# A change to a kernel

A Trainium2 kernel in Tile. Each change is traced through the code before it is run; then its result is given, and at the end why.

## The inputs

From the reference program:

~~~python
D_MODEL = 1024
BATCH = 1
SEQ = 1024
DEPTH = 2
N_MIXERS = 2
N_A_LAYERS = (DEPTH + N_MIXERS - 1) // N_MIXERS
N_B_LAYERS = DEPTH // N_MIXERS
D_FF = 4 * D_MODEL
RMS_EPS = 1e-6
ROPE_THETA = 10000.0
N_MOD = 6
D_RNN = 1280
LRU_BLOCKS = 5
LRU_BLOCK = D_RNN // LRU_BLOCKS
CONV_WIDTH = 4
LRU_C = 8.0
N_HEADS = 16
HEAD_DIM = D_MODEL // N_HEADS
KV_DIM = HEAD_DIM
IDX_HEADS = 8
IDX_DIM = 64
TOPK_MAX = 256
Q_BLOCK = 128
B_WIDTHS = (N_HEADS * HEAD_DIM, KV_DIM, KV_DIM, IDX_HEADS * IDX_DIM, IDX_DIM, IDX_HEADS)
B_IN = sum(B_WIDTHS)
B_SPLITS = tuple(int(v) for v in np.cumsum(B_WIDTHS)[:-1])
kernel_name = "hybrid_rglru_dsa_adaln_trunk"
_drawn_inputs = setup_inputs
def setup_inputs(seed: int = 0) -> dict:
    key = jax.random.key(seed)
    ks = iter(jax.random.split(key, 32))
    f32 = jnp.float32
    def nrm(shape, scale):
        return jax.random.normal(next(ks), shape, f32) * scale
    x = nrm((BATCH, SEQ, D_MODEL), 1.0)
    c = nrm((BATCH, D_MODEL), 1.0)
    norm_mix_g = 1.0 + nrm((DEPTH, D_MODEL), 0.02)
    norm_ffn_g = 1.0 + nrm((DEPTH, D_MODEL), 0.02)
    ada_w = nrm((DEPTH, D_MODEL, N_MOD * D_MODEL), D_MODEL ** -0.5)
    ada_b = nrm((DEPTH, N_MOD * D_MODEL), 0.01)
    a_w_in = nrm((N_A_LAYERS, D_MODEL, 2 * D_RNN), D_MODEL ** -0.5)
    a_conv_w = nrm((N_A_LAYERS, CONV_WIDTH, D_RNN), CONV_WIDTH ** -0.5)
    a_conv_b = nrm((N_A_LAYERS, D_RNN), 0.01)
    a_gate_r_w = nrm((N_A_LAYERS, LRU_BLOCKS, LRU_BLOCK, LRU_BLOCK), LRU_BLOCK ** -0.5)
    a_gate_r_b = nrm((N_A_LAYERS, D_RNN), 0.01)
    a_gate_i_w = nrm((N_A_LAYERS, LRU_BLOCKS, LRU_BLOCK, LRU_BLOCK), LRU_BLOCK ** -0.5)
    a_gate_i_b = nrm((N_A_LAYERS, D_RNN), 0.01)
    a_pow = jax.random.uniform(next(ks), (N_A_LAYERS, D_RNN), f32, 0.9, 0.999)
    s = a_pow ** (1.0 / LRU_C)
    a_lambda = jnp.log(s) - jnp.log1p(-s)
    a_w_out = nrm((N_A_LAYERS, D_RNN, D_MODEL), D_RNN ** -0.5)
    b_w_in = nrm((N_B_LAYERS, D_MODEL, B_IN), D_MODEL ** -0.5)
    b_q_norm_g = 1.0 + nrm((N_B_LAYERS, HEAD_DIM), 0.02)
    b_k_norm_g = 1.0 + nrm((N_B_LAYERS, KV_DIM), 0.02)
    b_w_out = nrm((N_B_LAYERS, N_HEADS * HEAD_DIM, D_MODEL), (N_HEADS * HEAD_DIM) ** -0.5)
    ffn_w1 = nrm((DEPTH, D_MODEL, D_FF), D_MODEL ** -0.5)
    ffn_w2 = nrm((DEPTH, D_FF, D_MODEL), D_FF ** -0.5)
    return {"x": x, "c": c, "norm_mix_g": norm_mix_g, "norm_ffn_g": norm_ffn_g,
            "ada_w": ada_w, "ada_b": ada_b, "a_w_in": a_w_in, "a_conv_w": a_conv_w,
            "a_conv_b": a_conv_b, "a_gate_r_w": a_gate_r_w, "a_gate_r_b": a_gate_r_b,
            "a_gate_i_w": a_gate_i_w, "a_gate_i_b": a_gate_i_b, "a_lambda": a_lambda,
            "a_w_out": a_w_out, "b_w_in": b_w_in, "b_q_norm_g": b_q_norm_g,
            "b_k_norm_g": b_k_norm_g, "b_w_out": b_w_out, "ffn_w1": ffn_w1, "ffn_w2": ffn_w2}
def setup_inputs(seed=0):
    import zlib
    import numpy as np
    out = dict(_drawn_inputs(seed))
    spreads = {}
    factors = {'norm_mix_g': 3.127,
     'norm_ffn_g': 3.694,
     'a_conv_b': 3.728,
     'a_gate_r_b': 8.0,
     'a_gate_i_b': 8.0,
     'b_q_norm_g': 24.32,
     'b_k_norm_g': 29.172}
    for name, (base, spread) in spreads.items():
        noise = np.random.default_rng([zlib.crc32(name.encode()), seed]).standard_normal(out[name].shape)
        drawn = base * np.exp(spread * noise) if base else spread * noise
        out[name] = __import__('jax').numpy.asarray(drawn.astype(out[name].dtype))
    for name, factor in factors.items():
        out[name] = (out[name] * factor).astype(out[name].dtype)
    return out
~~~

## The kernel

This version passes the check below. Parts that the changes do not touch are left out, as marked.

~~~python
from contextlib import ExitStack
import numpy as np
import concourse.bass as bass
import concourse.tile as tile
from concourse import mybir
from concourse.masks import make_identity
FT = mybir.dt.float32
FR = mybir.dt.float32r
BF = mybir.dt.bfloat16
AF = mybir.ActivationFunctionType
OP = mybir.AluOpType
AX = mybir.AxisListType
ET = mybir.EngineType
S = 1024
D = 1024
KT = 8
HT = 512
P = 128
# ... lines 19 to 39 left out
class Norm:
    def __init__(self, T, h):
        self.T, self.h = T, h
    def sq(self, kt):
        T, nc = self.T, self.T.nc
        x = T.x[self.h, kt]
        if kt == 0:
            self.acc = T.nlong()
            nc.scalar.activation(self.acc, x, AF.Square)
        else:
            sq = T.nshort()
            nc.scalar.activation(sq, x, AF.Square)
            nc.vector.tensor_tensor(self.acc, self.acc, sq, op=OP.add)
    def sq_all(self):
        for kt in range(KT):
            self.sq(kt)
    def stat(self, sums=None):
        T, nc = self.T, self.T.nc
        if sums is None:
            sums = T.ps()[:, 0:4]
            for c in range(4):
                nc.tensor.matmul(sums[:, c:c + 1], self.acc[:, c * P:(c + 1) * P], T.ones[:, 0:1],
                                 start=True, stop=True)
        r = T.small([P, 4], "rs")
        nc.vector.tensor_scalar(r, sums, 1.0 / D, EPS, op0=OP.mult, op1=OP.add)
        r2 = T.small([P, 4], "rs")
        nc.gpsimd.tensor_tensor(r2, r, T.mhalf[:, 0:4], op=OP.pow)
        self.dg = T.nlong()
        for c in range(4):
# ... lines 69 to 75 stand in the diff
            nc.scalar.copy(self.rstd, ps)
        else:
            self.rstd = ps
    def apply1(self, kt, A, sh, first=False):
        T, nc = self.T, self.T.nc
        t = T.nshort()
        hh, hl = T.tileR(), T.tileR()
        a, b = A[:, kt:kt + 1], sh[:, kt:kt + 1]
        if first:
            nc.gpsimd.tensor_tensor(t, T.x[self.h, kt], self.rstd, op=OP.mult)
            nc.scalar.activation(hh, t, AF.Identity, bias=b, scale=a)
            nc.scalar.activation(t, t, AF.Identity, bias=b, scale=a)
            nc.vector.tensor_tensor(hl, t, hh.bitcast(FT), op=OP.subtract)
        else:
            nc.vector.tensor_tensor(t, T.x[self.h, kt], self.rstd, op=OP.mult)
            nc.vector.tensor_scalar(t, t, a, b, op0=OP.mult, op1=OP.add)
            nc.scalar.copy(hh, t)
            nc.gpsimd.tensor_tensor(hl, t, hh.bitcast(FT), op=OP.subtract)
        return hh, hl
    def apply(self, A, sh):
        return [self.apply1(kt, A, sh) for kt in range(KT)]
class FFN:
    NP = FF // 256
    def __init__(self, T, l, g2, hx, tail):
        self.T, self.l, self.g2, self.hx, self.tail = T, l, g2, hx, tail
        self.W1, self.W2, self.H = {}, {}, {}
    def load1(self, p):
        T, w1 = self.T, self.T.i["ffn_w1"]
        self.W1[p] = [T.weights(w1[self.l, q * 512:(q + 1) * 512, p * 256:(p + 1) * 256]
                                .rearrange("(k p) c -> p k c", p=P), [4, 256]) for q in range(2)]
    def load2(self, p, c):
        T, w2 = self.T, self.T.i["ffn_w2"]
        self.W2[p, c] = T.weights(w2[self.l, 2 * p * P:(2 * p + 2) * P, c * 512:(c + 1) * 512]
                                  .rearrange("(j p) c -> p j c", p=P), [2, 512])
    def f1(self, p, h, square="dve", mid={}):
        T, nc = self.T, self.T.nc
        pd = T.pd()
        for kt in range(KT):
            if kt in mid:
                mid[kt]()
            wh, wl = self.W1[p][kt // 4]
            for j in range(2):
                s = slice(j * P, (j + 1) * P)
                T.mm3(pd[:, j], (wh[:, kt % 4, s], wl[:, kt % 4, s]), self.hx[h][kt], kt == 0, kt == KT - 1)
        for j in range(2):
            r = T.tmp("r")
            nc.scalar.activation(r, pd[:, j], AF.Relu)
            if square == "dve":
                nc.vector.tensor_tensor(r, r, r, op=OP.mult)
            else:
                nc.scalar.activation(r, r, AF.Square)
            qh, ql = T.hidR(), T.hidR()
            nc.scalar.copy(qh, r)
            nc.gpsimd.tensor_tensor(ql, r, qh.bitcast(FT), op=OP.subtract)
            self.H[p, h, j] = (qh, ql)
            T.pump()
    def f2(self, ps_, h, m0=0, m1=KT, load=False):
        T, nc = self.T, self.T.nc
        kk = [(p, j) for p in ps_ for j in range(2)]
        for m in range(m0, m1):
# ... lines 136 to 138 left out
            ps = T.ps()
            s = slice(m % 4 * P, (m % 4 + 1) * P)
            for k, (p, j) in enumerate(kk):
                wh, wl = self.W2[p, m // 4]
                T.mm3(ps, (wh[:, j, s], wl[:, j, s]), self.H[p, h, j], k == 0, k == len(kk) - 1)
            xt = T.x[h, m]
            nc.vector.scalar_tensor_tensor(xt, ps, self.g2[:, m:m + 1], xt, op0=OP.mult, op1=OP.add)
            if ps_[-1] == self.NP - 1:
                self.tail(h, m)
            T.pump()
    def single(self, h, p0=0, mid={}, done=0):
        NP = self.NP
        for p in range(p0, min(p0 + 4, NP)):
            if p >= p0 + done:
                self.load1(p)
                self.f1(p, h, "act", mid)
        for p in range(p0, NP, 2):
            self.f2([p, p + 1], h, load=True)
            for q in (p + 4, p + 5):
                if q < NP:
                    self.load1(q)
                    self.f1(q, h, "act", mid)
class Trunk:
    def __init__(self, ctx, tc, ins, out):
# ... lines 163 to 166 left out
        self.const = ctx.enter_context(tc.tile_pool(name="const", bufs=1))
        self.wp = ctx.enter_context(tc.tile_pool(name="wp", bufs=5))
        self.smp = ctx.enter_context(tc.tile_pool(name="smp", bufs=6))
        self.np = ctx.enter_context(tc.tile_pool(name="np", bufs=3))
        self.act = ctx.enter_context(tc.tile_pool(name="act", bufs=54))
        self.psum = ctx.enter_context(tc.tile_pool(name="psum", bufs=8, space=bass.MemoryType.PSUM))
        self.dram = ctx.enter_context(tc.tile_pool(name="dram", bufs=1, space=bass.MemoryType.DRAM))
        self.tp = None
        self.n = 0
        self.x, self.xd = {}, {}
        self.fill = []
        self.fillpe = []
# ... lines 179 to 192 stand in the diff
        return f"{s}{self.n}"
    def ps(self):
        return self.psum.tile([P, 512], FT, name=self.nm("ps"), tag="ps", bufs=4)
    def pd(self):
        return self.psum.tile([P, 2, 512], FT, name=self.nm("pd"), tag="pd", bufs=2)
    def tile(self):
        return self.act.tile([P, HT], FT, name=self.nm("a"), tag="a")
    def tileR(self):
        return self.act.tile([P, HT], FR, name=self.nm("a"), tag="a")
    def tmp(self, s="t"):
        return self.tp.tile([P, HT], FT, name=self.nm(s), tag="t")
    def tmpR(self, s="t"):
        return self.tp.tile([P, HT], FR, name=self.nm(s), tag="t")
# ... lines 206 to 209 left out
    def hidR(self):
        return self.tmpR("hid") if self.layer == 0 or self.hidpool else self.tileR()
    def small(self, shape, tag):
        return self.smp.tile(shape, FT, name=self.nm(tag), tag=tag)
    def pepump(self, n=1):
        for _ in range(n):
            if self.fillpe:
                self.fillpe.pop(0)()
    def mix(self, w=1):
        self.due += w * self.rate
        while self.due >= 1 and self.bg is not None:
            self.due -= 1
            if next(self.bg, self) is self:
                self.bg = None
    def finish(self):
        for _ in self.bg or ():
            pass
        self.bg = None
    def pump(self, n=1):
        for _ in range(n):
            if self.fill:
                self.fill.pop(0)()
    def drain(self):
        while self.fill:
            self.fill.pop(0)()
    def weights(self, srcs, shape):
        nc = self.nc
        raw = self.wp.tile([P] + shape, FT, name=self.nm("raw"), tag="raw", bufs=3)
        if not isinstance(srcs, list):
            srcs = [(Ellipsis, srcs)]
        for idx, src in srcs:
            nc.sync.dma_start(raw if idx is Ellipsis else raw[idx], src)
        wh = self.wp.tile([P] + shape, FR, name=self.nm("wh"), tag="wh")
        wl = self.wp.tile([P] + shape, FR, name=self.nm("wl"), tag="wl")
        nc.scalar.copy(wh, raw)
        self.lo.append(self.lo.pop(0))
        eng = nc.gpsimd if self.lo[-1] else nc.vector
        eng.tensor_tensor(wl, raw, wh.bitcast(FT), op=OP.subtract)
        return wh, wl
    def mm3(self, out, w, x, start, stop):
        pe = self.nc.tensor
        (wh, wl), (xh, xl) = w, x
        pe.matmul(out, wh, xh, start=start, stop=False)
        pe.matmul(out, wh, xl, start=False, stop=False)
        pe.matmul(out, wl, xh, start=False, stop=stop)
# ... lines 255 to 267 left out
        ps = self.ps()
# ... lines 269 to 320 left out
    def ada(self, l, j, gain=None):
        nc = self.nc
        m = self.const.tile([P, KT], FT, name=f"mod{l}{j}")
        self.mod[l, j] = m
        st = {}
        def mac(k):
            if k == 0:
                st["acc"] = [self.tile(), self.tile()]
# ... lines 329 to 338 left out
        def fin():
            t = self.small([P, KT], "adat")
            for c in range(2):
# ... lines 342 to 344 left out
                nc.vector.tensor_reduce(t[:, c * 4:c * 4 + 4], ps.rearrange("p (b k) -> p b k", b=4),
                                        axis=AX.X, op=OP.add)
# ... lines 347 to 357 left out
            tk[t] = pool.tile([P, D], FT, name=self.nm("st"), tag="st")
# ... lines 359 to 362 left out
        for kt in range(KT):
# ... lines 364 to 368 left out
    def startup(self, pool, norm, normb):
        nc, V, A = self.nc, self.nc.vector, self.nc.scalar
# ... lines 371 to 373 left out
            return pool.tile([P, D], FT, name=self.nm("st"), tag="st")
        tk = self.load_x(0, pool)
        self.params()
        ss = self.small([P, 4], "rs")
# ... lines 378 to 382 left out
        norm.bc(keep=self.nlong())
        pd = [self.pd(), self.pd()]
# ... lines 385 to 424 left out
        for kt in range(KT):
# ... lines 426 to 428 left out
        for kt in range(KT):
            h.append(norm.apply1(kt, A0, S0, first=True))
            wh = self.wp.tile([P, 768], FR, name=self.nm("wh"), tag="wh")
            wl = self.wp.tile([P, 768], FR, name=self.nm("wl"), tag="wl")
# ... lines 433 to 442 left out
        ss = self.small([P, 4], "rs")
# ... lines 444 to 448 left out
    def mixer0(self, hx, g1, tail, first, plan):
        nc, V, A, G = self.nc, self.nc.vector, self.nc.scalar, self.nc.gpsimd
# ... lines 451 to 457 left out
        def proj(W, h):
            pd = self.pd()
            pss = [pd[:, 0], pd[:, 1]]
            for kt in range(KT):
                wh, wl = W[kt // 4]
# ... lines 463 to 497 left out
        def lru(u, h):
            rw = [self.i[n][0, u].rearrange("(k p) c -> p k c", p=P) for n in ("a_gate_r_w", "a_gate_i_w")]
            wh, wl = self.weights([((slice(None), q), rw[q]) for q in range(2)], [2, 2, 256])
# ... lines 501 to 536 left out
        def oproj(u, h):
            W = [self.weights(w_out[0, (2 * u + j) * P:(2 * u + j + 1) * P, :], [D]) for j in range(2)]
            for m in range(KT):
                ps = self.ps()
                s = slice(m * P, (m + 1) * P)
                for j in range(2):
                    wh, wl = W[j]
                    self.mm3(ps, (wh[:, s], wl[:, s]), Y[u, h, j], j == 0, j == 1)
                xt = self.x[h, m]
# ... lines 546 to 551 left out
        for k, step in enumerate(plan):
# ... lines 553 to 557 left out
    def l1_consts(self):
# ... lines 559 to 562 left out
        self.qtab = [pool.tile([P, 8, 64], FT, name=f"qtab{k}") for k in range(2)]
# ... lines 564 to 568 left out
        self.rstd_b = pool.tile([P, HT], FT, name="rstd_b")
# ... lines 570 to 599 left out
        def second_half():
            for k in self.K:
                k.append(self.tileR())
            ktabs(1, load_base())
        self.second_half = second_half
# ... lines 605 to 608 left out
    def rope(self, x, C, Sn, n):
        V, G = self.nc.vector, self.nc.gpsimd
        s = self.tile()[:, 0:n * 64].rearrange("p (n d) -> p n d", d=64)
        V.tensor_tensor(s[:, :, 0:32], x[:, :, 32:64], Sn[:, :, 0:32], op=OP.mult)
        V.tensor_tensor(s[:, :, 32:64], x[:, :, 0:32], Sn[:, :, 32:64], op=OP.mult)
        G.tensor_tensor(x, x, C, op=OP.mult)
        V.tensor_tensor(x, x, s, op=OP.add)
        return x
    def proj_tok(self, hx, t, W, n):
        ps = self.ps()
        s = slice((t % 4) * P, (t % 4 + 1) * P)
        pe = self.nc.tensor
        for kt in range(KT):
            hh, hl = hx[kt]
            wh, wl = W[kt // 2]
            a, b = wh[:, kt % 2, 0:n], wl[:, kt % 2, 0:n]
            pe.matmul(ps[:, 0:n], hh[:, s], a, start=kt == 0, stop=False)
            pe.matmul(ps[:, 0:n], hh[:, s], b, start=False, stop=False)
            pe.matmul(ps[:, 0:n], hl[:, s], a, start=False, stop=kt == KT - 1)
            yield
        return ps
    def b_cols(self, pieces):
        n = sum(b - a for a, b in pieces)
        W = []
        for q in range(4):
            srcs, o = [], 0
            for a, b in pieces:
                src = self.i["b_w_in"][0, q * 256:(q + 1) * 256, a:b].rearrange("(k p) c -> p k c", p=P)
                srcs.append(((slice(None), slice(None), slice(o, o + b - a)), src))
                o += b - a
            W.append(self.weights(srcs, [2, n]))
        return W, n
    def rstd_cols(self, ss, n, div):
        nc = self.nc
        r = self.small([P, n], "rq")
        nc.vector.tensor_scalar(r, ss, 1.0 / div, EPS, op0=OP.mult, op1=OP.add)
        r2 = self.small([P, n], "rq")
        nc.gpsimd.tensor_tensor(r2, r, self.mhalf[:, 0:n], op=OP.pow)
        return r2
    def split_heads(self, r, nh, parity):
        nc = self.nc
        out = []
        for g in range(nh // 4):
# ... lines 652 to 656 left out
            out.append(z)
        return out
    def turn4(self, z, dst):
        nc = self.nc
        ps = self.ps()
        for b in range(4):
            nc.tensor.transpose(ps.bitcast(FR)[:, b * P:(b + 1) * P], z[:, b * P:(b + 1) * P], self.identR)
        if isinstance(dst, list):
            for b in range(4):
                nc.scalar.copy(dst[b], ps[:, b * P:(b + 1) * P])
        else:
            nc.scalar.copy(dst, ps)
    def kv_steps(self, h, hx):
        nc, V, A, G = self.nc, self.nc.vector, self.nc.scalar, self.nc.gpsimd
        W = []
        def step(t):
            if not W:
                W.extend(self.b_cols([(1024, 1280), (1664, 1736)]))
            ps = yield from self.proj_tok(hx, t, *W)
            A.copy(self.Vt[:, t, 0:64], ps[:, 64:128])
            V.tensor_tensor(self.Vt[:, t, 64:128], ps[:, 64:128], self.Vt[:, t, 0:64].bitcast(FT), op=OP.subtract)
            V.tensor_scalar(self.wi[:, t], ps[:, 320:328], 8.0 ** -0.5 * 0.125, None, op0=OP.mult)
            if t >= 2:
                self.qi[t] = self.tile()
                A.copy(self.qi[t][:, 0:128], ps[:, 128:256])
            kk = self.smp.tile([P, 2, 64], FT, name=self.nm("kk"), tag="kk", bufs=2)
            ss = self.small([P, 1], "ss")
            A.activation(kk[:, 0], ps[:, 0:64], AF.Square, accum_out=ss)
            rs = self.rstd_cols(ss, 1, 64)
            A.copy(kk[:, 1], ps[:, 256:320])
            A.activation(kk[:, 0], ps[:, 0:64], AF.Identity, scale=rs)
            r = self.rope(kk, self.ktab[0, h][:, t % 4], self.ktab[1, h][:, t % 4], 2)
            z = self.tileR()
            zv = z.rearrange("p (l e u d) -> p l e u d", l=2, e=2, u=2)
            for u in range(2):
                A.copy(zv[:, 0, :, u], r)
                G.tensor_tensor(zv[:, 1, :, u], r, zv[:, 0, :, u].bitcast(FT), op=OP.subtract)
            dst = [k[t // 4][:, (t % 4) * P:(t % 4 + 1) * P] for k in self.K]
            return [lambda: self.turn4(z, dst)]
        return [lambda t=t: step(t) for t in range(4 * h, 4 * h + 4)]
    def qi_steps(self, h, hx):
        A = self.nc.scalar
        W = []
        def step(t):
            if not W:
                W.extend(self.b_cols([(1280, 1664)]))
            ps = yield from self.proj_tok(hx, t, *W)
            A.copy(self.qi[t][:, 128:512], ps[:, 0:384])
            Ci = self.ktab[0, h][:, t % 4, 1:2].to_broadcast([P, 8, 64])
            Si = self.ktab[1, h][:, t % 4, 1:2].to_broadcast([P, 8, 64])
            r = self.rope(self.qi[t].rearrange("p (n d) -> p n d", d=64), Ci, Si, 8)
            zs = self.split_heads(r, 8, False)
# ... lines 709 to 739 stand in the diff
        def step(hd):
            if hd == 0:
                self.sc[t] = self.scp.tile([P, L], FT, name=f"sc{t}")
            sc = self.sc[t]
            q = self.qiT[t][hd // 4][:, (hd % 4) * P:(hd % 4 + 1) * P]
            ps = self.ps2(L)
            for c0 in range(0, L, 512):
                n = min(512, L - c0)
                nc.tensor.matmul(ps[:, c0:c0 + n], q, self.K[1][c0 // 512][:, 0:n], start=True, stop=False)
                nc.tensor.matmul(ps[:, c0:c0 + n], q, self.K[3][c0 // 512][:, 0:n], start=False, stop=True)
            w = self.wi[:, t, hd:hd + 1]
            if hd == 0:
                V.tensor_scalar(sc, ps[:, 0:L], 0.0, w, op0=OP.max, op1=OP.mult)
            else:
                for c0 in range(0, L, 512):
                    n = min(512, L - c0)
                    r = self.tmp("ir")
                    A.activation(r[:, 0:n], ps[:, c0:c0 + n], AF.Relu)
                    V.scalar_tensor_tensor(sc[:, c0:c0 + n], r[:, 0:n], w, sc[:, c0:c0 + n], op0=OP.mult, op1=OP.add)
            if hd == 7:
                nc.gpsimd.affine_select(sc[:, t * P:L], sc[:, t * P:L], pattern=[[-1, P]], base=0,
                                        channel_multiplier=1, compare_op=OP.is_ge, fill=DEAD)
        return [lambda hd=hd: step(hd) for hd in range(8)]
    def ps2(self, L):
        return self.ps() if L <= 512 else self.pd().rearrange("p a b -> p (a b)")
    def topk_steps(self, t):
        nc, V = self.nc, self.nc.vector
        sc = self.sc[t]
        L = (t + 1) * P
        self.mask[t] = sc
        def step():
            m8 = self.small([P, 8], "m8")
            V.max(m8, sc)
            V.match_replace(sc, m8, sc, FLAG)
# ... lines 774 to 780 stand in the diff
        self.OT = [(self.tileR(), self.tileR()) for _ in range(KT)]
        st = {}
        wide = h == 1
        slots = 10 if wide else 8
        step = 1 if wide else 2
        heads = [(u, i) for u in units for i in range(0, 4, step)]
        def qk(u, i0):
            t, g, p = u
            L = (t + 1) * P
            mk = self.mask[t]
            if i0 == 0 and before:
                before(u)
            while u not in self.turned:
                self.turn_next()
            pd = self.pd()
            mx = self.small([P, step], "mx")
            sl = []
            for e in range(step):
                i = i0 + e
                q = self.qT[u][:, i * P:(i + 1) * P]
                ps = pd[:, e] if not wide else pd.rearrange("p a b -> p (a b)")
# ... lines 802 to 805 left out
                if wide:
                    s = self.wp.tile([P, S], FT, name=self.nm("s"), tag=("wh", "wl")[i % 2])
                else:
                    n = min(4 // (t + 1), 4)
                    if i % n == 0:
                        st[u, "s"] = self.tmp("s")
                    s = st[u, "s"][:, (i % n) * L:(i % n + 1) * L]
                V.tensor_tensor_reduce(s[:, 0:L], ps[:, 0:L], mk[:, 0:L], 1.0, 3 * NEG, OP.add, OP.max,
                                       mx[:, e:e + 1])
                sl.append(s)
                st[u, i] = s
            nm = self.small([P, step], "nm")
            V.tensor_scalar(nm, mx, -1.0, None, op0=OP.mult)
            z = self.small([P, step], "sm")
            for e in range(step):
                A.activation(sl[e][:, 0:L], sl[e][:, 0:L], AF.Exp, bias=nm[:, e:e + 1], accum_out=z[:, e:e + 1])
            r = self.small([P, step], "rr")
            V.reciprocal(r, z)
            for e in range(step):
                G.tensor_tensor(sl[e][:, 0:L], sl[e][:, 0:L], r[:, e:e + 1].to_broadcast([P, L]), op=OP.mult)
        def turn(u, kt):
            ps = self.ps()
            for i in range(4):
                pe.transpose(ps[:, i * P:(i + 1) * P], st[u, i][:, kt * P:(kt + 1) * P], self.ident)
            ph, pl = self.np.tile([P, HT], FR, name=self.nm("nl"), tag="nl", bufs=4), self.tmpR("pl")
            A.copy(ph, ps)
            V.tensor_tensor(pl, ps, ph.bitcast(FT), op=OP.subtract)
            st[u, "p", kt] = (ph, pl)
        def pv(u, kt):
            t, g, p = u
            if kt == 0:
                st[u, "pv"] = self.ps()
            ps = st[u, "pv"]
            ph, pl = st.pop((u, "p", kt))
# ... lines 840 to 845 left out
            o = O[t, g]
            a, b = (slice(0, 64), slice(64, 128)) if p == 0 else (slice(64, 128), slice(0, 64))
            A.copy(o[a], ps[b])
            V.tensor_tensor(o[a], ps[a], o[a], op=OP.add)
            if p == 1:
                s = slice((t % 4) * P, (t % 4 + 1) * P)
                for i in range(4):
                    oh, ol = self.OT[4 * g + i]
                    A.copy(oh[:, s], o[:, i * P:(i + 1) * P])
# ... lines 855 to 861 stand in the diff
            for kt in range(nk):
                want = 4 * k + 4 * kt / nk + 6 if wide else len(heads) * step
                while done * step < want and done < len(heads) and live + cost(heads[done][0]) * step / 4 <= slots:
                    live += cost(heads[done][0]) * step / 4
                    qk(*heads[done])
                    done += 1
                    self.mix(step / 2)
                turn(u, kt)
                self.mix()
                pvq.append((u, kt))
                if len(pvq) > 2:
# ... lines 873 to 909 stand in the diff
    def store(self, h):
        nc = self.nc
        for t in range(4):
            for c in range(2):
                ps = self.ps()
                for b in range(4):
                    nc.tensor.transpose(ps[:, b * P:(b + 1) * P], self.x[h, 4 * c + b][:, t * P:(t + 1) * P],
                                        self.ident)
                o = self.tmp("o")
# ... lines 919 to 922 left out
    def run(self):
        tc = self.tc
        mod = self.mod = {}
        N = {}
        hm, hf = {}, {}
        def pool(st, name, bufs):
            return st.enter_context(tc.tile_pool(name=name, bufs=bufs))
        def sqs(key):
            def tail(h, m):
                if m == 0:
                    N[key, h] = Norm(self, h)
                N[key, h].sq(m)
            return tail
        def none(h, m):
# ... lines 937 to 944 stand in the diff
                while len(turns) > lag:
                    turn_next()
                yield
        def turn_next():
            for g in turns.pop(0):
                g()
        def flush():
            while turns:
                turn_next()
        self.turn_next, self.turned = turn_next, set()
        NJ = 8
        sq1 = sqs("m1")
        def tail(h, m):
            sq1(h, m)
            self.spill(h, m)
        self.layer = 0
        N["m0", 0], N["m0", 1] = Norm(self, 0), Norm(self, 1)
        with ExitStack() as st:
            hm[0], first = self.startup(pool(st, "start", 9), N["m0", 0], N["m0", 1])
        F = FFN(self, 0, None, hf, None)
        with ExitStack() as st:
            self.tp = pool(st, "tmp0", 19)
            self.lru_params()
            macs, fin = self.ada(0, 2)
            self.fill += macs + [fin]
            self.ada_fill([(0, 4, self.gffn(0)), (0, 3), (0, 5)])
            def nB():
                N["m0", 1].bc()
                hm[1] = N["m0", 1].apply(mod[0, 1], mod[0, 0])
            def nA():
                N["f0", 0].bc()
                hf[0] = N["f0", 0].apply(mod[0, 4], mod[0, 3])
            def f1(p):
                self.drain()
                F.load1(p)
                F.f1(p, 0)
            def f1b():
                def bcB():
                    N["f0", 1].bc()
                    hf[1] = N["f0", 1].apply(mod[0, 4], mod[0, 3])
                F.load1(1)
                F.f1(1, 0, mid={4: lambda: N["f0", 1].stat(), 6: bcB})
            plan = ["g10", "l00", "l10", "c20", "o00", "g20", "o10", "l20",
                    "c30", "g30", "o20", "l30", nB, "c40", "g40", "o30", "l40",
                    "c01", "g01", "o40", "l01", "c11", "g11", "o01", "l11", "c21", "g21", "o11", "l21",
                    lambda: N["f0", 0].stat(), "c31", "g31", "c41", "o21", "l31", "g41", "l41", nA, "o31",
                    lambda: f1(0), "o41", f1b]
            self.mixer0(hm, lambda: mod[0, 2], sqs("f0"), first, plan)
            self.drain()
            F.g2, F.tail = mod[0, 5], tail
            self.ada_fill([(1, 1, self.gmix(1)), (1, 0), (1, 2), (1, 4, self.gffn(1)), (1, 3), (1, 5)])
            F.load2(0, 0), F.load2(0, 1)
            F.f1(0, 1), F.f1(1, 1)
            for p in range(NJ):
                if p:
                    F.load2(p, 0), F.load2(p, 1)
                for h in range(2):
                    F.f2([p], h)
                if p + 2 < NJ:
                    F.load1(p + 2)
                    F.f1(p + 2, 0), F.f1(p + 2, 1)
            self.drain()
            F.single(0, NJ)
        self.layer = 1
        l1 = self.ctx.enter_context(ExitStack())
        self.l1p = pool(l1, "l1", 1)
        self.scp = self.l1p
        with ExitStack() as st:
            self.tp = pool(st, "tmpt", 12)
            self.hidpool = self.tp
            self.qi, self.qiT, self.qT, self.sc = {}, {}, {}, {}
            hm[0] = []
            def start():
                N["m1", 0].bc()
                hm[0] += N["m1", 0].apply(mod[1, 1], mod[1, 0])
                self.l1_consts()
            def idx(t):
                flush()
                for f in self.idx_steps(t):
                    f()
                self.fill += self.topk_steps(t)
            N["m1", 0].stat()
            F.load1(NJ)
            F.f1(NJ, 1)
# ... lines 1029 to 1035 stand in the diff
                    F.f1(p + 1, 1)
                F.load2(p, 0), F.load2(p, 1)
                F.f2([p], 1)
# ... lines 1039 to 1067 stand in the diff
            flush()
        with ExitStack() as st:
# ... lines 1070 to 1099 stand in the diff
            def before(u):
                t = u[0]
# ... lines 1102 to 1108 stand in the diff
            FFN(self, 1, mod[1, 5], hf, none).single(1)
            self.store(1)
def _rope_tables():
    ang = np.arange(S, dtype=np.float32)[:, None] * np.asarray(ROPE_INV, dtype=np.float32)[None, :]
    c, s = np.cos(ang.astype(np.float64)), np.sin(ang.astype(np.float64))
    return (np.concatenate([c, c], axis=1).astype(np.float32),
            np.concatenate([-s, s], axis=1).astype(np.float32))
def build(nc, aps, out):
    with tile.TileContext(nc) as tc:
        with ExitStack() as ctx:
            Trunk(ctx, tc, aps, out).run()
def kernel(**inputs):
    import concourse.bacc as _bacc
    from concourse.bass_utils import run_bass_kernel_spmd as _run
# ... lines 1123 to 1125 left out
    for name in INS + ["rope_c", "rope_s"]:
        a = np.ascontiguousarray({"rope_c": cos, "rope_s": sin}[name] if name.startswith("rope") else inputs[name])
# ... lines 1128 to 1133 left out
~~~

## The check

Each version is built for the chip and then run in the instruction-level simulator with its race detector on. The run must end, and the outputs must be finite and agree with the reference within bounds. A version can fail by a data race, a semaphore race, a deadlock, NaN or inf, wrong values, a read of memory that it has not written, or a refusal by the build. The simulator fills memory that was never written with NaN and refuses most reads of bytes that still belong to an earlier tile. Tile gives a tile its slot at its first write; tiles of one tag take their slots in the order in which the code first writes them, while other ready work may be reordered; a deadlock over slots is found when the kernel is built. The race detector takes semaphore waits and drains, with what follows from them, as order. Queue order serves between TensorE's matmuls and transposes, except in the row-tile case below; on another engine it does not order a compute instruction's write after an earlier compute instruction's read, whatever the distance. It also counts as data races, when nothing orders them, two engines on one PSUM bank and 32-partition quadrant, reads included; two matmuls from different row tiles of one tiling mode into one bank and quadrant; and two Pool instructions in which different Q7 cores both read or both write the same 16 partitions, the cores being counted from each operand's start partition. A wait on an engine's compute instruction covers its earlier compute instructions. Most reads of SBUF or PSUM bytes last written under another tensor's name are refused, padding included.

## Change 1, to the kernel above

~~~diff
--- before.py
+++ after.py
@@ -69,7 +69,7 @@
             nc.vector.tensor_scalar(self.dg[:, c * P:(c + 1) * P], T.ident, r2[:, c:c + 1], None, op0=OP.mult)
     def bc(self, keep=None):
         T, nc = self.T, self.T.nc
-        ps = T.ps()
+        ps = T.ps() if keep is None else T.pd()[:, 0]
         nc.tensor.matmul(ps, T.ones, self.dg, start=True, stop=True)
         if keep is not None:
             self.rstd = keep
@@ -179,14 +179,13 @@
         self.bg, self.rate, self.due = None, 1, 0
         self.lo = [1]
         self.ada_late = []
-        self.WO = None
         self.ident = self.const.tile([P, P], FT, name="ident")
         make_identity(nc, self.ident)
         self.identR = self.const.tile([P, P], FR, name="identR")
         nc.vector.tensor_copy(self.identR, self.ident)
         self.ones = self.const.tile([P, P], FT, name="ones")
         nc.vector.memset(self.ones, 1.0)
-        self.mhalf = self.const.tile([P, 16], FT, name="mhalf")
+        self.mhalf = self.const.tile([P, 32], FT, name="mhalf")
         nc.vector.memset(self.mhalf, -0.5)
     def nm(self, s):
         self.n += 1
@@ -709,31 +708,42 @@
             self.qiT[t] = [self.tileR(), self.tileR()]
             return [lambda z=z, d=d: self.turn4(z, d) for z, d in zip(zs, self.qiT[t])]
         return [lambda t=t: step(t) for t in range(max(2, 4 * h), 4 * h + 4)]
-    def q_steps(self, h, hx):
-        nc, V, A = self.nc, self.nc.vector, self.nc.scalar
-        W = {}
-        def step(g, t):
-            if g not in W:
-                W[g] = self.b_cols([(512 * g, 512 * g + 512)])
-            ps = yield from self.proj_tok(hx, t, *W[g])
-            q = self.tile()
-            A.activation(q, ps, AF.Square)
-            ss = self.small([P, 8], "ssq")
-            V.tensor_reduce(ss, q.rearrange("p (n d) -> p n d", d=64), axis=AX.X, op=OP.add)
-            rs = self.rstd_cols(ss, 8, 64)
-            qv = q.rearrange("p (n d) -> p n d", d=64)
-            V.tensor_tensor(qv, ps.rearrange("p (n d) -> p n d", d=64),
-                            rs.rearrange("p (n o) -> p n o", o=1).to_broadcast([P, 8, 64]), op=OP.mult)
-            r = self.rope(qv, self.qtab[0][:, t:t + 1].to_broadcast([P, 8, 64]),
-                          self.qtab[1][:, t:t + 1].to_broadcast([P, 8, 64]), 8)
+    def q_group(self, h, g, hx):
+        nc, V, A, pe = self.nc, self.nc.vector, self.nc.scalar, self.nc.tensor
+        W, _ = self.b_cols([(512 * g, 512 * g + 512)])
+        ps = [self.ps() for _ in range(4)]
+        for kt in range(KT):
+            hh, hl = hx[kt]
+            a, b = W[kt // 2][0][:, kt % 2], W[kt // 2][1][:, kt % 2]
+            for t in range(4):
+                s = slice(t * P, (t + 1) * P)
+                pe.matmul(ps[t], hh[:, s], a, start=kt == 0, stop=False)
+                pe.matmul(ps[t], hh[:, s], b, start=False, stop=False)
+                pe.matmul(ps[t], hl[:, s], a, start=False, stop=kt == KT - 1)
+            yield
+        ss = self.small([P, 32], "ssq")
+        q = []
+        for t in range(4):
+            q.append(self.tmp("q").rearrange("p (n d) -> p n d", d=64))
+            A.activation(q[t].rearrange("p n d -> p (n d)"), ps[t], AF.Square)
+            V.tensor_reduce(ss[:, 8 * t:8 * t + 8], q[t], axis=AX.X, op=OP.add)
+        rs = self.rstd_cols(ss, 32, 64)
+        out = []
+        for t in range(4):
+            T = 4 * h + t
+            V.tensor_tensor(q[t], ps[t].rearrange("p (n d) -> p n d", d=64),
+                            rs[:, 8 * t:8 * t + 8].rearrange("p (n o) -> p n o", o=1).to_broadcast([P, 8, 64]),
+                            op=OP.mult)
+            r = self.rope(q[t], self.qtab[0][:, T:T + 1].to_broadcast([P, 8, 64]),
+                          self.qtab[1][:, T:T + 1].to_broadcast([P, 8, 64]), 8)
             zs = self.split_heads(r, 8, True)
             for p in range(2):
-                self.qT[t, g, p] = self.tileR()
-            def turn(p):
-                self.turn4(zs[p], self.qT[t, g, p])
-                self.turned.add((t, g, p))
-            return [lambda p=p: turn(p) for p in range(2)]
-        return [lambda g=g, t=t: step(g, t) for g in range(2) for t in range(4 * h, 4 * h + 4)]
+                self.qT[T, g, p] = self.tileR()
+            def turn(p, T=T, zs=zs):
+                self.turn4(zs[p], self.qT[T, g, p])
+                self.turned.add((T, g, p))
+            out.append([lambda p=p, turn=turn: turn(p) for p in range(2)])
+        return out
     def idx_steps(self, t):
         nc, V, A = self.nc, self.nc.vector, self.nc.scalar
         L = (t + 1) * P
@@ -774,7 +784,7 @@
         def fin():
             V.tensor_scalar(sc, sc, 2 * DEAD, NEG, op0=OP.is_gt, op1=OP.mult)
         return [step] * (TOPK // 8) + [fin]
-    def attention(self, h, before=None, after=None):
+    def attention(self, h, before=None):
         nc, V, A, G, pe = self.nc, self.nc.vector, self.nc.scalar, self.nc.gpsimd, self.nc.tensor
         units = [(t, g, p) for g in range(2) for t in range(4 * h, 4 * h + 4) for p in range(2)]
         O = {}
@@ -855,7 +865,7 @@
                     G.tensor_tensor(ol[:, s], o[:, i * P:(i + 1) * P], oh[:, s].bitcast(FT), op=OP.subtract)
         def cost(u):
             return 4 if wide or u[0] >= 2 else u[0] + 1
-        done, live = 0, 0.0
+        done, live, self.units = 0, 0.0, 0
         pvq = []
         for k, u in enumerate(units):
             nk = u[0] + 1
@@ -873,37 +883,33 @@
                     pv(*pvq.pop(0))
                     self.mix()
             live -= cost(u)
+            self.units = k + 1
             self.pump()
-            if after:
-                after(k)
         while pvq:
             pv(*pvq.pop(0))
-    def out_weights(self, ch):
+    def out_weights(self, g, ch):
         return [self.weights(self.i["b_w_out"][0, q * 256:(q + 1) * 256, ch * 512:(ch + 1) * 512]
-                             .rearrange("(k p) c -> p k c", p=P), [2, 512]) for q in range(4)]
-    def proj_out(self, h, g1, tail, mid):
-        nc = self.nc
+                             .rearrange("(k p) c -> p k c", p=P), [2, 512]) for q in (2 * g, 2 * g + 1)]
+    def proj_out(self, h, g1, g, tail=None):
         for ch in range(2):
-            W = self.WO if ch == 0 and self.WO else self.out_weights(ch)
-            if ch == 0:
-                self.WO = None
-                self.reload(h)
+            W = self.out_weights(g, ch)
             for mi in range(4):
                 m = 4 * ch + mi
                 ps = self.ps()
                 s = slice(mi * P, (mi + 1) * P)
-                for kt in range(KT):
-                    wh, wl = W[kt // 2]
-                    self.mm3(ps, (wh[:, kt % 2, s], wl[:, kt % 2, s]), self.OT[kt], kt == 0, kt == KT - 1)
+                for k in range(4):
+                    wh, wl = W[k // 2]
+                    self.mm3(ps, (wh[:, k % 2, s], wl[:, k % 2, s]), self.OT[4 * g + k], k == 0, k == 3)
+                    yield
                 xt = self.x[h, m]
-                nc.vector.scalar_tensor_tensor(xt, ps, g1[:, m:m + 1], xt, op0=OP.mult, op1=OP.add)
-                tail(h, m)
-                mid(h, m)
+                self.nc.vector.scalar_tensor_tensor(xt, ps, g1[:, m:m + 1], xt, op0=OP.mult, op1=OP.add)
+                if tail:
+                    tail(h, m)
     def spill(self, h, m):
         if (h, m) not in self.xd:
             self.xd[h, m] = self.dram.tile([P, HT], FT, name=f"xd{h}{m}")
         self.nc.scalar.dma_start(self.xd[h, m], self.x[h, m])
-    def reload(self, h, spilled=False):
+    def reload(self, h):
         for m in range(KT):
             self.x[h, m] = self.tile()
             self.nc.sync.dma_start(self.x[h, m], self.xd[h, m])
@@ -937,8 +943,12 @@
             pass
         turns = []
         def steps(fs, lag=2):
-            for _ in feed(fs, lag):
+            run(feed(fs, lag))
+        def run(gen):
+            for _ in gen:
                 pass
+        def feed_q(h, g, hx):
+            turns.extend((yield from self.q_group(h, g, hx)))
         def feed(fs, lag=2):
             for f in fs:
                 turns.append((yield from f()))
@@ -1029,7 +1039,8 @@
             start()
             blocks = [lambda: steps(self.kv_steps(0, hm[0]), 4),
                       lambda: (flush(), steps(self.qi_steps(0, hm[0]), 4)),
-                      lambda: idx(2), lambda: idx(3)]
+                      lambda: idx(2), lambda: idx(3), lambda: None,
+                      lambda: (flush(), run(feed_q(0, 0, hm[0])))]
             for p in range(NJ, F.NP):
                 if p + 1 < F.NP:
                     F.load1(p + 1)
@@ -1039,29 +1050,22 @@
                 if blocks:
                     blocks.pop(0)()
             self.hidpool = None
-        with ExitStack() as st:
-            self.tp = pool(st, "tmpa", 12)
             self.lo = [1, 0]
-            q = self.q_steps(0, hm[0])
-            steps(q[:2], 3)
             N["m1", 1].stat()
-            steps(q[2:4], 3)
+            for k, _ in enumerate(feed_q(0, 1, hm[0])):
+                if k == 3:
+                    N["m1", 1].bc(keep=self.rstd_b)
+                    hm[1] = N["m1", 1].apply(mod[1, 1], mod[1, 0])
+                    self.second_half()
             self.drain()
-            hm[1] = []
             def background():
-                yield from feed(q[4:5], 2)
-                N["m1", 1].bc(keep=self.rstd_b)
-                yield from feed(q[5:], 2)
+                yield from feed(self.kv_steps(1, hm[1]), 2)
+                yield from feed(self.qi_steps(1, hm[1]), 2)
                 flush()
-                self.reload(1)
-                for kt in range(KT):
-                    hm[1].append(N["m1", 1].apply1(kt, mod[1, 1], mod[1, 0]))
-                    for _ in range(2):
-                        yield
-                self.second_half()
-                yield
-                yield from feed(self.kv_steps(1, hm[1]), 2)
-                self.WO = self.out_weights(0)
+                self.reload(0)
+                while self.units < 8 + 1:
+                    yield
+                yield from self.proj_out(0, mod[1, 2], 0)
             self.bg, self.rate = background(), 1
             self.attention(0)
             self.finish()
@@ -1070,30 +1074,22 @@
             self.scp = pool(st, "sc", 1)
             self.tp = pool(st, "tmp1", 5)
             self.lo = [0]
-            self.proj_out(0, mod[1, 2], sqs("f1"), none)
-            qi = self.qi_steps(1, hm[1])
-            steps(qi[:1], 4)
+            run(self.proj_out(0, mod[1, 2], 1, sqs("f1")))
             N["f1", 0].stat()
-            steps(qi[1:3], 4)
+            idx(4), idx(5)
             N["f1", 0].bc()
             hf[0] = N["f1", 0].apply(mod[1, 4], mod[1, 3])
-            steps(qi[3:], 4)
-            for t in (4, 5, 6, 7):
-                self.fillpe += self.idx_steps(t)
-                self.fillpe.append(lambda t=t: self.fill.extend(self.topk_steps(t)))
+            idx(6), idx(7)
             def tail1(h, m):
                 if m == 0:
                     self.reload(1)
                 if m == 3:
                     hm[2] = N["m1", 1].apply(mod[1, 1], mod[1, 0])
-            F = FFN(self, 1, mod[1, 5], hf, tail1)
             self.lo = [1]
-            F.load1(0)
-            F.f1(0, 0, "act")
-            flush()
-            F.single(0, mid={k: self.pepump for k in range(KT)}, done=1)
+            FFN(self, 1, mod[1, 5], hf, tail1).single(0)
             self.lo = [1, 0]
-            steps(self.q_steps(1, hm[2]), 3)
+            run(feed_q(1, 0, hm[2]))
+            run(feed_q(1, 1, hm[2]))
             self.lo = [1]
             self.store(0)
             flush()
@@ -1102,7 +1098,9 @@
                 while len(self.fill) > 33 * (7 - t):
                     self.pump()
             self.attention(1, before)
-            self.proj_out(1, mod[1, 2], sqs("f1"), none)
+            self.reload(1)
+            run(self.proj_out(1, mod[1, 2], 0))
+            run(self.proj_out(1, mod[1, 2], 1, sqs("f1")))
             N["f1", 1].stat()
             N["f1", 1].bc()
             hf[1] = N["f1", 1].apply(mod[1, 4], mod[1, 3])
~~~

### Trace

1. Hunks in order.
 - `bc` with `keep` takes `T.pd()[:, 0]` (tag pd, 2 slots) instead of `T.ps()` (tag ps, 4 slots).
 - `self.WO` goes; `mhalf` widens to 32 columns.
 - `q_steps` becomes `q_group`: four ps banks, one [P,32] `ssq`, four `tmp("q")`, and four turn lists returned at the end.
 - `attention` loses `after` and gains `self.units`.
 - `out_weights` and `proj_out` work per group g, with yields and no reload.
 - `run` and `feed_q` are added.
 - `feed_q(0, 0)` becomes block 5 of the FFN loop. `feed_q(0, 1)` runs after the loop, with `bc(keep)`, `apply` and `second_half` at k == 3. Pool tmpa goes.
 - The background becomes kv, qi, `reload(0)`, a wait on `units`, then `proj_out(0, .., 0)`.
 - The tail runs group 1, then `idx(4..7)`, then the plain FFN. `reload(1)` stands before the last projections.

2. PSUM in `q_group`. `ps = [self.ps() for _ in range(4)]` takes all four ps slots, one bank each. With kt=0, t=0..3, each bank gets its own start=True; at kt=7 each gets its own stop. Does a start wipe a neighbour's group? The Trainium skill's PSUM page says a first matmul clears bits only within its own bank and quadrants. The groups lie in four banks, so none loses its sum.

3. Can anything inside the group ask for a fifth ps slot? `feed_q(0, 1)` yields after each kt; k == 3 is after kt=3, all four banks open. There `bc(keep=self.rstd_b)` now takes pd, and nobody holds pd then. `apply` uses `nshort` and `tileR`. `second_half` appends K tiles and calls `ktabs(1, load_base())`, whose lines are left out; nothing printed shows a ps request. `stat()` takes ps before the group and its reader follows at once. Block 5 calls `flush()` before the group, so its turn4 banks precede. No cycle follows from printed lines.

4. Operands. `W[kt // 2][0][:, kt % 2]` is [P,512] and `hh[:, s]` is [P,128], so the output is [P,512]. `ss` is filled in columns 0-7, 8-15, 16-23 and 24-31 before `rstd_cols(ss, 32, 64)`, which reads `mhalf[:, 0:32]`, all memset. GpSimd's pow touches SBUF only. `T = 4 * h + t` gives qtab rows 0-3 or 4-7. The closures bind `T=T, zs=zs, turn=turn`, so no late binding mixes units. Squares are overwritten in `q[t]` after their reduce; Tile orders that.

5. Tag a, 54 slots, at p=13 (block 5). Live are x[1] 8, hf[1] 16 (read until `f1(15,1)` at p=14), hm[0] 16 and K 4: 44. Hidden tiles go to tmpt through `hidpool`. Where do the z tiles of `split_heads` live? Those lines are left out, but the old `steps(self.q_steps(1, ..), 3)` kept six z in flight beside a 5-slot tmp1, so tag a is the likely place. All four t are split before any turn: 8 z, with one rope scratch counted beside them, gives 53 at most. That fits by at least one. The qT tiles take slots only at their turn, each after its z's last read.

6. After the loop. hf[1] is gone: hm[0] 16, K 4, z 8, x[1] 8 = 36. At k == 3 `apply` adds two and releases one x[1] tile per kt: at most 44, and at most 48 with the four new K tiles, which take slots only at their first write. kt 4..7 release what is left of hm[0]; only then come the new z: at most 32 + 8 + scratch = 41. x[1] is still the original layer output, since `spill` only reads it, so `hm[1]` without a reload has right values.

7. tmp tag. `q_group` holds 4 q tiles. In tmpt (12) H[14,1] adds 4. In tmp1 (5) the four fit, as rope's scratch is tag a. Attention(0) now uses tmpt with 12, the old tmpa count.

8. Does the background read OT before it is written? `proj_out(0, .., 0)` needs the pv of unit 7, kt=3. The condition `self.units < 8 + 1` opens after unit 8. The queue lags by two: after unit 7 it holds (7,2),(7,3); unit 8 pops (7,2) and only unit 9 pops (7,3). At `units` = 9 the last pv is therefore still missing, and the mix after unit 9's turn comes before the pop. A suspicion worth counting.

9. Mixes by the end of unit 8. Turns: 2(1+2+3+4)+1 = 21. Pvs: 19. qk calls with 8 slots: units 8-11 cost 6 and half of 12 costs 2, so 25 calls. The total is 65. The background needs 4 kv steps of 8+1 yields and 4 qi steps of 9, which is 72, before its 73rd resume reaches `reload(0)` and the wait. Unit 9 makes mix 66, then the pv of (7,3), then mix 67. The projection starts at 73 at the earliest, after that pv in code order. The guard alone is one short, but the count closes it.

10. Tag a in attention(0). OT group 1 gets slots at the pv of unit 9, after 71 mixes, when the last qi step has issued kt=7 and hm[1] is free. Then K 8, OT 16, qT 3, qi and qiT about 7: near 35. Earlier, with hm[1] alive, 16+8+OT 8+qT 12 at most+few stays below 54. At `reload(0)`, 8 more fit.

11. Background banks. proj ps 1, pv ps 1, turn or turn4 ps 1: three of four. Weights: kv 4, then qi 4, then 2 per ch, of 5. Turn lists: the first finished kv step pops down to lag 2, and `qk` pops its own unit if it is not yet turned; the lists are in g, t order.

12. x and reload. Both halves were spilled in layer 0's tail. `reload(0)` precedes both group additions, group 1 adds on top and alone runs `sqs("f1")`. x[1] is reloaded in `tail1` for hm[2] through `rstd_b`, and again after attention(1), before both additions. Tile tracks the DRAM tiles. The old OT is read by group 1 before attention(1) replaces it.

13. Tail. `idx(4..7)` flushes, writes the scores and queues topk; `before` pumps the rest. FFN single: hf 16, x[0] 8, K 8, H 16 = 48. At its tail: x[0] 8, K 8, H 8, x[1] 8, hm[2] up to 16 = 48. Before attention(1): hm[2] 16, x[0] 8, K 8, z up to 16 = 48 plus scratch.

14. Weighing. The riskiest new access is group 0's projection reading OT columns of t=3; the 65-against-72 count closes it. Residual risks are the 53 of 54 slots at p=13, should unprinted tiles of tag a be alive, and unprinted ps use in `second_half`; the latter would be a slot deadlock. The forecast is a pass.

Verdict before the run: it passes the check (chance of passing: 77 in 100).

### Result

The version passed the check.

## Why change 1 passed

A near version deadlocked:

~~~text
DeadlockException: Deadlock detected!
Tile ps2053_10305 (needed by I-10306, InstMatmult from kernel.py::73) is waiting for a slot of tag 'ps' of pool 'psum' (bufs=4); all of that tag's slots are held by ps2049_10253, ps2050_10254, ps2051_10255, ps2052_10256.
Tile wh2164_10622 (needed by I-10624, InstTensorCopy from kernel.py::243) is waiting for a slot of tag 'wh' of pool 'wp' (bufs=5); all of that tag's slots are held by wh2044_10243, wh2047_10249, wh2155_10601, wh2158_10608, wh2161_10615.
[cut]
~~~

From that version to this one:

~~~diff
--- before.py
+++ after.py
@@ -70,5 +70,5 @@
     def bc(self, keep=None):
         T, nc = self.T, self.T.nc
-        ps = T.ps()
+        ps = T.ps() if keep is None else T.pd()[:, 0]
         nc.tensor.matmul(ps, T.ones, self.dg, start=True, stop=True)
         if keep is not None:
~~~

The weakest place is inside `q_group`. `ps = [self.ps() for _ in range(4)]` fills tag ps, which has `bufs=4`, and the four sums stay open until kt = 7. In `feed_q(0, 1)`, at `k == 3`, the code calls `N["m1", 1].bc(keep=self.rstd_b)`. With `T.ps()` there, `bc` wants a fifth slot while all four banks are unfinished.

The near version's run shows this. `ps2053_10305`, needed by an `InstMatmult`, waits while `ps2049` to `ps2052` hold every slot. The names are consecutive, so they fit the group's four banks followed directly by `bc`. `wh2044` and `wh2047` fit the group's last two weight tiles, for kt 4 to 7, and the later `wh2164` queues behind them. Why those matmuls did not go ahead of `bc` is not printed; likely TensorE work was kept in code order.

`T.ps() if keep is None else T.pd()[:, 0]` moves this one request to tag pd, whose two slots are idle then, since layer 0's FFN is finished. The other `keep` call, in startup, gives its pd tile back after `nc.scalar.copy`.

The rule is from the task's statement and the message: a tile needs a free slot of its tag at its first write, and a cycle over slots is refused when the kernel is built.

On a chip. No chip run of this version is shown, and a pass in the simulator leaves that open.

The trace in hindsight. Step 3 decided it: it asked for "a fifth ps slot" at `k == 3` and closed that with the pd tile. It left out startup, where `bc(keep=self.nlong())` changes tag too; that is safe.



The recount of steps 8 and 9 agrees: 21 + 19 + 25 = 65 mixes against 4·9 + 4·9 = 72 yields, so the last pv of unit 7, in unit 9, comes first.

Step 5's 53 of 54 rested on the left-out `split_heads` lines and a guess about z's tag. Step 3 also rested on the unprinted `ktabs` and `load_base`. The pass settles both doubts for slots; the exact count stays unconfirmed.

To carry over. When a change opens as many PSUM tiles as a tag has slots and yields before closing them, check the tag of every tile that the code run at those yields requests, helper calls included.
